# A change to a kernel

A Trainium2 kernel in Tile. Each change is traced through the code before it is run; then its result is given, and at the end why.

## The inputs

From the reference program:

~~~python
D_MODEL = 1024
BATCH = 1
SEQ = 512
DEPTH = 2
A_HEADS = 4
A_HEAD_DIM = 64
A_WIDTH = A_HEADS * 2 * A_HEAD_DIM
Q_BLOCK = 128
B_WIDTH = 512
B_GROUPS = 4
B_GROUP_DIM = B_WIDTH // B_GROUPS
B_CHUNK = 128
C_HEADS = 8
C_HEAD_DIM = 64
C_WIDTH = C_HEADS * C_HEAD_DIM
C_PATTERNS = ((128, 1), (512, 4), (2048, 16))
C_BLOCK = 128
N_BRANCH = 3
BRANCH_WIDTH = 512
IN_COLS = 4 * A_WIDTH + 3 * B_WIDTH + 4 * C_WIDTH + N_BRANCH * D_MODEL
ROPE_THETA = 500000.0
ROPE_FRAC = 4
EPS = 1e-6
kernel_name = 'hybrid_diffattn_sgu_dilated_gated_merge'
_drawn_inputs = setup_inputs
def setup_inputs(seed: int = 0) -> dict:
    key = jax.random.key(seed)
    ks = jax.random.split(key, 16)
    f32 = jnp.float32
    x = jax.random.normal(ks[0], (BATCH, SEQ, D_MODEL), f32)
    positions = jnp.broadcast_to(jnp.arange(SEQ, dtype=jnp.int32)[None, :], (BATCH, SEQ))
    norm_g = 1.0 + 0.05 * jax.random.normal(ks[1], (DEPTH, D_MODEL), f32)
    w_in = jax.random.normal(ks[2], (DEPTH, D_MODEL, IN_COLS), f32) * D_MODEL ** -0.5
    lam_q1 = 0.1 * jax.random.normal(ks[3], (DEPTH, A_HEAD_DIM), f32)
    lam_k1 = 0.1 * jax.random.normal(ks[4], (DEPTH, A_HEAD_DIM), f32)
    lam_q2 = 0.1 * jax.random.normal(ks[5], (DEPTH, A_HEAD_DIM), f32)
    lam_k2 = 0.1 * jax.random.normal(ks[6], (DEPTH, A_HEAD_DIM), f32)
    subln_g = 1.0 + 0.05 * jax.random.normal(ks[7], (DEPTH, 2 * A_HEAD_DIM), f32)
    sgu_ln_g = 1.0 + 0.05 * jax.random.normal(ks[8], (DEPTH, B_WIDTH), f32)
    sgu_ln_b = 0.02 * jax.random.normal(ks[9], (DEPTH, B_WIDTH), f32)
    sgu_w = jax.random.normal(ks[10], (DEPTH, B_GROUPS, B_CHUNK, B_CHUNK), f32) * B_CHUNK ** -0.5
    sgu_b = 1.0 + 0.1 * jax.random.normal(ks[11], (DEPTH, B_GROUPS, B_CHUNK), f32)
    w_branch = jax.random.normal(ks[12], (DEPTH, N_BRANCH, BRANCH_WIDTH, D_MODEL), f32) * BRANCH_WIDTH ** -0.5
    w_out = jax.random.normal(ks[13], (DEPTH, D_MODEL, D_MODEL), f32) * (2.0 * D_MODEL) ** -0.5
    final_g = 1.0 + 0.05 * jax.random.normal(ks[14], (D_MODEL,), f32)
    return {'x': x, 'positions': positions, 'norm_g': norm_g, 'w_in': w_in,
            'lam_q1': lam_q1, 'lam_k1': lam_k1, 'lam_q2': lam_q2, 'lam_k2': lam_k2,
            'subln_g': subln_g, 'sgu_ln_g': sgu_ln_g, 'sgu_ln_b': sgu_ln_b,
            'sgu_w': sgu_w, 'sgu_b': sgu_b, 'w_branch': w_branch, 'w_out': w_out,
            'final_g': final_g}
def setup_inputs(seed=0):
    import zlib
    import numpy as np
    out = dict(_drawn_inputs(seed))
    spreads = {}
    factors = {'lam_q1': 2.984,
     'lam_k1': 3.338,
     'lam_q2': 3.522,
     'subln_g': 4.694,
     'sgu_ln_g': 8.0,
     'sgu_ln_b': 28.677,
     'sgu_b': 2.706}
    for name, (base, spread) in spreads.items():
        noise = np.random.default_rng([zlib.crc32(name.encode()), seed]).standard_normal(out[name].shape)
        drawn = base * np.exp(spread * noise) if base else spread * noise
        out[name] = __import__('jax').numpy.asarray(drawn.astype(out[name].dtype))
    for name, factor in factors.items():
        out[name] = (out[name] * factor).astype(out[name].dtype)
    return out
~~~

## The kernel

This version passes the check below.

~~~python
import math
from functools import partial
from contextlib import ExitStack, contextmanager
import concourse.bass as bass
import concourse.tile as tile
from concourse import mybir
from concourse._compat import with_exitstack
from concourse.masks import make_identity
F32 = mybir.dt.float32
F32R = mybir.dt.float32r
BF16 = mybir.dt.bfloat16
I32 = mybir.dt.int32
AF = mybir.ActivationFunctionType
ALU = mybir.AluOpType
AX = mybir.AxisListType
PSUM = bass.MemoryType.PSUM
P = 128
D = 1024
S = 512
DEPTH = 2
KC = D // P
EPS = 1e-6
BIG = 3.0e38
GELU_C = math.sqrt(2.0 / math.pi)
C_AQ, C_AK, C_AV, C_AZ = 0, 512, 1024, 1536
C_U, C_VB, C_BZ = 2048, 2560, 3072
C_CQ, C_CK, C_CV, C_CZ = 3584, 4096, 4608, 5120
C_GL = 5632
BR_A, BR_B, BR_C = 0, 1, 2
RAWB = 2
PRIO = 300
LOMOD = 5
FIRST_G = 32
FILLS = 25
STEPS = ((0, 1), (2,), (3,))
PAIRS = (("q", 0, "k", 0), ("z", 0, "q", 1), ("k", 1, "z", 1), ("q", 2, "k", 2), ("z", 2, "q", 3), ("k", 3, "z", 3))
NEEDS = ((0,), (1, 2), (3,), (4, 5))
NEEDS_Z = (1, 2, 4, 5)
EIGHT = {("pp", br, i) for br in (BR_A, BR_C) for i in range(6) if (br, i) != (BR_C, 5)}
EIGHT |= {("bz2", 0), ("bz2", 2), ("gl2", BR_B, 0)}
def plan():
    start = [("vb",), ("val", BR_A), ("val", BR_C), ("mix",), ("pp", BR_A, 0)]
    a = [("pp", BR_A, 1), ("pp", BR_A, 2), ("u2", 0)] + [("pp", BR_A, i) for i in range(3, 6)] + [("vbn",), ("u2", 2), ("bz2", 0), ("pp", BR_C, 0)]
    c = [("pp", BR_C, i) for i in range(1, 6)] + [("bz2", 2)]
    gl = [("gl2", n, d) for d in (0, 2, 4, 6) for n in (BR_B, BR_A, BR_C)]
    pb = [("pb", n, d) for d in (0, 2, 4, 6) for n in (BR_B, BR_A, BR_C)]
    end = gl[:1] + [("after", "C"), ("sgu",)] + gl[1:2]
    for i in range(12):
        end += [pb[i], ("pb", pb[i][1], pb[i][2] + 1)] + gl[i + 2 : i + 3]
    return start + a + [("after", "A")] + c + end + [("out",)]
COLS = {BR_A: (C_AQ, C_AK, C_AV, C_AZ), BR_C: (C_CQ, C_CK, C_CV, C_CZ)}
def pair_units(it, a, b):
    return [("T", a), ("T", b)] if it in EIGHT else [("S", a, b)]
def item_units(it):
    kind = it[0]
    if kind in ("vb", "val"):
        c = C_VB if kind == "vb" else C_AV if it[1] == BR_A else C_CV
        return [("M", c, k) for k in range(4)]
    if kind in ("u2", "bz2"):
        c = C_U if kind == "u2" else C_BZ
        return pair_units(it, c + it[1] * P, c + it[1] * P + P)
    if kind == "pp":
        cols = dict(zip("qkvz", COLS[it[1]]))
        a, i, b, j = PAIRS[it[2]]
        c = cols[a] + i * P, cols[b] + j * P
        return pair_units(it, *c)
    if kind == "gl2":
        c = C_GL + it[1] * D + it[2] * P
        return pair_units(it, c, c + P)
    if kind == "pb":
        return [("B", it[1], it[2] // 2)] if it[2] % 2 == 0 else []
    if kind == "out":
        return [("O", e) for e in range(8)]
    return []
GROUPS = [u for it in plan() for u in item_units(it)]
UNITS = [u for g in GROUPS for u in ([("T", g[1]), ("T", g[2])] if g[0] == "S" else [g])]
NU = len(UNITS)
NSLOT = 6
@with_exitstack
def hybrid_kernel(ctx: ExitStack, tc, xT, posr, wpack, tabs, cvec, pvec, rvec, lamv, sguw, outT):
    nc = tc.nc
    V, A, G, T = nc.vector, nc.scalar, nc.gpsimd, nc.tensor
    SE = (G, V, G, G)
    def pool(name, bufs=1, **kw):
        return ctx.enter_context(tc.tile_pool(name=name, bufs=bufs, **kw))
    const = pool("const")
    wp = pool("wp")
    per = pool("per")
    att = pool("att")
    tmp = pool("tmp")
    sm = pool("sm", bufs=4)
    dr = pool("dr", space=bass.MemoryType.DRAM)
    pj_p = pool("pj", bufs=2, space=PSUM)
    s_p = pool("s", bufs=2, space=PSUM)
    to_p = pool("to", bufs=4, space=PSUM)
    def t2k(tag, bufs=2, dt=F32, name=None):
        return tmp.tile([P, S], dt, tag=tag, bufs=bufs, name=name or tag)
    def t4k(tag, bufs, dt=F32, name=None):
        return att.tile([P, 2, S], dt, tag=tag, bufs=bufs, name=name or tag)
    def ps_pj():
        return pj_p.tile([P, S], F32, tag="pj", name="ps_pj")
    def ps_s():
        return s_p.tile([P, S], F32, tag="s", name="ps_s")
    def ps_to():
        return to_p.tile([P, S], F32, tag="to", name="ps_to")
    raws, slots = {}, []
    newest = [None, None]
    @contextmanager
    def behind_weights():
        with tc.issue_after(newest[0]), tc.issue_after(newest[1]):
            yield
    made, used, loaded, split_up = [0], [0], [0], [0]
    def load():
        while loaded[0] < min(split_up[0] + RAWB, NU * DEPTH):
            raws[loaded[0]] = raw = wp.tile([P, 1024], F32, tag="raw", bufs=RAWB, name="raw")
            nc.sync.dma_start(out=raw, in_=wpack[loaded[0]])
            loaded[0] += 1
    def load_half(u, i):
        if i == 0:
            raws[u] = wp.tile([P, 1024], F32, tag="raw", bufs=RAWB, name="raw")
            loaded[0] += 1
        nc.sync.dma_start(out=raws[u][:, i * S : i * S + S], in_=wpack[u, :, i * S : i * S + S])
    def slot(src, dst=None):
        if dst is None:
            made[0] += 1
            hi = wp.tile([P, S], F32R, tag="whi", bufs=NSLOT, name="whi")
            lo = wp.tile([P, S], F32R, tag="wlo", bufs=NSLOT - 1, name="wlo")
        else:
            hi, lo = dst
        on_g = made[0] % LOMOD == 0 and made[0] > FIRST_G
        with tc.high_priority(offset=PRIO):
            newest[0] = A.activation(out=hi, in_=src, func=AF.Copy).ins
            r = (G if on_g else V).tensor_tensor(out=lo, in0=src, in1=hi.bitcast(F32), op=ALU.subtract)
            if not on_g:
                newest[1] = r.ins
        slots.append((hi, lo))
    def weights():
        for l in range(DEPTH):
            for g in GROUPS:
                u = split_up[0]
                load()
                if g[0] == "S":
                    r1, r2 = raws.pop(u), raws.pop(u + 1)
                    a11, a12, a21, a22 = r1[:, :S], r1[:, S:], r2[:, :S], r2[:, S:]
                    t12, t34 = t4k("pr", 2, name="t12"), t4k("pr", 2, name="t34")
                    s1, s2, s3, s4 = t12[:, 0, :], t12[:, 1, :], t34[:, 0, :], t34[:, 1, :]
                    slot(a11)
                    yield
                    slot(a12)
                    yield
                    slot(a22)
                    with tc.high_priority(offset=PRIO):
                        SE[0].tensor_tensor(out=s1, in0=a21, in1=a22, op=ALU.add)
                        SE[1].tensor_tensor(out=s2, in0=s1, in1=a11, op=ALU.subtract)
                        SE[2].tensor_tensor(out=s3, in0=a11, in1=a21, op=ALU.subtract)
                        SE[3].tensor_tensor(out=s4, in0=a12, in1=s2, op=ALU.subtract)
                    split_up[0] += 2
                    load()
                    yield
                    for src in (s2, s3, s1, s4):
                        slot(src)
                        yield
                    continue
                raw = raws.pop(u)
                for i in range(2):
                    dst = None
                    if g[0] == "O" and g[1] >= KC // 2 and l == DEPTH - 1:
                        k = 2 * g[1] + i - KC
                        dst = xh[:, k, :], xl[:, k, :]
                    slot(raw[:, i * S : i * S + S], dst)
                    if i == 1:
                        split_up[0] += 1
                        load()
                    yield
    wgen = weights()
    def ahead(n=NSLOT):
        while made[0] - used[0] < n:
            if next(wgen, 0) == 0:
                return
    def take(n):
        while len(slots) < n:
            next(wgen)
        out = slots[:n]
        del slots[:n]
        return out
    def spent(n):
        used[0] += n
        ahead()
    one = const.tile([P, 1], F32, name="one")
    V.memset(one, 1.0)
    A.activation(out=one, in_=one, func=AF.Copy)
    pv = const.tile([P, 42], F32, name="pv")
    nc.scalar.dma_start(out=pv, in_=pvec)
    ng = pv[:, 0:16].rearrange("p (l k) -> p l k", l=DEPTH)
    fg = pv[:, 16:24]
    ln = pv[:, 26:42].rearrange("p (l i g) -> p l i g", l=DEPTH, i=2)
    cv = const.tile([P, 12], F32, name="cv")
    posi = const.tile([P, 32], I32, name="posi")
    tab = const.tile([P, 2, S], F32, name="tab")
    xh = per.tile([P, KC, S], F32R, name="xh")
    xl = per.tile([P, KC, S], F32R, name="xl")
    mh = per.tile([P, 4, 4, 256], F32R, name="mh")
    ml = per.tile([P, 4, 4, 256], F32R, name="ml")
    class X:
        def __init__(self, first=False):
            self.first = first
            self.h = att.tile([P, KC, S], F32R, tag="vs", name="xuh")
            self.l = []
            self.f = []
            self.ss = t2k("ob", name="ssum")
        def raw(self, kc):
            if kc % 2 == 0:
                self.f.append(t4k(("pth", "ptl")[kc // 4], 3, name="xf"))
            return self.f[kc // 2][:, kc % 2, :]
        def take(self, kc, l):
            xf = self.f[kc // 2][:, kc % 2, :]
            if kc % 2 == 0:
                self.l.append(t4k(("kh", "q")[kc // 4], 2, F32R, name="xul"))
            xl_ = self.l[kc // 2][:, kc % 2, :]
            A.activation(out=self.h[:, kc, :], in_=xf, func=AF.Copy, scale=ng[:, l, kc : kc + 1])
            V.scalar_tensor_tensor(
                out=xl_, in0=xf, scalar=ng[:, l, kc : kc + 1], in1=self.h[:, kc, :].bitcast(F32), op0=ALU.mult,
                op1=ALU.subtract,
            )
            self.square(kc)
        def square(self, kc, c=slice(0, S), part=False):
            xf = self.f[kc // 2][:, kc % 2, c]
            if kc == 0:
                A.activation(out=self.ss[:, c], in_=xf, func=AF.Square)
            else:
                sq = t2k("t1", name="sq")
                A.activation(out=sq[:, c], in_=xf, func=AF.Square)
                if part and kc == KC - 1:
                    self.sq = sq
                    return
                (V if kc == KC - 1 or self.first or c.start else G).tensor_tensor(out=self.ss[:, c], in0=self.ss[:, c], in1=sq[:, c], op=ALU.add)
        def pair(self, kc):
            return self.h[:, kc, :], self.l[kc // 2][:, kc % 2, :]
    x0 = X(True)
    for kc in range(KC):
        nc.sync.dma_start(out=x0.raw(kc), in_=xT[kc])
        if kc < 4:
            load_half(kc // 2, kc % 2)
    ident = const.tile([P, P], F32, name="ident")
    make_identity(nc, ident)
    ones = const.tile([P, P], F32, name="ones")
    V.memset(ones, 1.0)
    mhalf = const.tile([P, 4], F32, name="mhalf")
    V.memset(mhalf, -0.5)
    cosr = const.tile([P, S], F32, name="cosr")
    sinr = const.tile([P, S], F32, name="sinr")
    neglam = const.tile([P, DEPTH], F32, name="neglam")
    sg = const.tile([P, DEPTH], F32, name="sg")
    def tables():
        nc.scalar.dma_start(out=cv, in_=cvec)
        nc.scalar.dma_start(out=posi, in_=posr)
        G.memset(cosr, 1.0)
        G.memset(sinr, 0.0)
        r32 = t2k("ob", name="r32")
        hl = sm.tile([P, 2, 32], F32R, tag="r32", bufs=1, name="r32r")
        t, k = (t2k("sh", name="turn")[:, :320] for _ in range(2))
        ang, turns, kk, sn, nsn, cs, m = (r32[:, 32 * i : 32 * i + 32] for i in range(7))
        M0, M1 = 1.5 * 2.0**23, 1.5 * 2.0**35
        V.tensor_copy(out=ang, in_=posi)
        V.tensor_scalar(out=ang, in0=ang, scalar1=cv[:, 0:1], scalar2=None, op0=ALU.mult)
        V.tensor_copy(out=hl[:, 0, :], in_=ang)
        V.tensor_tensor(out=hl[:, 1, :], in0=ang, in1=hl[:, 0, :].bitcast(F32), op=ALU.subtract)
        def frac(t, k, mg):
            G.tensor_scalar(out=k, in0=t, scalar1=mg, scalar2=mg, op0=ALU.add, op1=ALU.subtract)
            G.tensor_tensor(out=t, in0=t, in1=k, op=ALU.subtract)
        G.tensor_tensor(
            out=t.rearrange("p (a j c) -> p a j c", a=2, j=5),
            in0=hl.bitcast(F32).unsqueeze(2).to_broadcast([P, 2, 5, 32]),
            in1=cv[:, 2:12].rearrange("p (a j) -> p a j", a=2).unsqueeze(3).to_broadcast([P, 2, 5, 32]), op=ALU.mult,
        )
        frac(t, k, M1)
        frac(t, k, M0)
        V.tensor_reduce(out=turns, in_=t.rearrange("p (i c) -> p c i", i=10), axis=AX.X, op=ALU.add)
        frac(turns, kk, M0)
        A.activation(out=sn, in_=turns, func=AF.Sin, scale=2.0 * math.pi)
        G.tensor_scalar(out=nsn, in0=sn, scalar1=-1.0, scalar2=None, op0=ALU.mult)
        V.scalar_tensor_tensor(out=m, in0=turns, scalar=-1.0, in1=turns, op0=ALU.mult, op1=ALU.max)
        A.activation(out=cs, in_=m, func=AF.Sin, scale=-2.0 * math.pi, bias=cv[:, 1:2])
        trig = dr.tile([3, 8, S], F32, name="trig")
        for i, t in enumerate((cs, nsn, sn)):
            nc.sync.dma_start(out=trig[i].rearrange("f (g j) -> (f g) j", j=32), in_=t)
        for b in (0, 64):
            for r in (0, 8):
                nc.sync.dma_start(out=cosr[b + r : b + r + 8, :], in_=trig[0])
                nc.sync.dma_start(out=sinr[b + r : b + r + 8, :], in_=trig[1 + r // 8])
    def lambdas():
        nc.sync.dma_start(out=tab, in_=tabs)
        lam_in = t2k("z", 5, name="lam_in")
        nc.sync.dma_start(out=lam_in, in_=lamv.partition_broadcast(P))
        l4 = lam_in.rearrange("p (l q t d) -> p l q t d", l=DEPTH, q=2, t=2)
        lp = t2k("z", 5, name="lp")
        lpv = lp[:, : DEPTH * 2 * 64].rearrange("p (l q d) -> p l q d", l=DEPTH, q=2)
        le = const.tile([P, DEPTH * 2], F32, name="le")
        lam_init = [0.8 - 0.6 * math.exp(-0.3 * l) for l in range(DEPTH)]
        for l in range(DEPTH):
            V.tensor_tensor(out=lpv[:, l], in0=l4[:, l, :, 0, :], in1=l4[:, l, :, 1, :], op=ALU.mult)
            V.tensor_reduce(out=le[:, 2 * l : 2 * l + 2], in_=lpv[:, l], axis=AX.X, op=ALU.add)
        A.activation(out=le, in_=le, func=AF.Exp)
        for l in range(DEPTH):
            nl = neglam[:, l : l + 1]
            V.tensor_tensor(out=nl, in0=le[:, 2 * l + 1 : 2 * l + 2], in1=le[:, 2 * l : 2 * l + 1], op=ALU.subtract)
            V.tensor_scalar(out=nl, in0=nl, scalar1=-lam_init[l], scalar2=None, op0=ALU.add)
            V.tensor_scalar(
                out=sg[:, l : l + 1], in0=pv[:, 24 + l : 25 + l], scalar1=0.5 * (1.0 - lam_init[l]), scalar2=None,
                op0=ALU.mult,
            )
    tables()
    for kc in range(KC):
        x0.take(kc, 0)
        if kc % 2 == 1:
            ahead(min(NSLOT, kc + 1))
    ahead()
    def rms_sum(sqs):
        n = sqs[0].shape[-1] // P
        ps = ps_s()
        for b in range(n):
            for i, sq in enumerate(sqs):
                T.matmul(
                    ps[:, b : b + 1], lhsT=sq[:, b * P : (b + 1) * P], rhs=ones[:, 0:1], start=i == 0,
                    stop=i == len(sqs) - 1,
                )
        ro = sm.tile([P, 4], F32, tag="ro", name="ro")[:, :n]
        V.tensor_scalar(out=ro, in0=ps[:, :n], scalar1=1.0 / D, scalar2=EPS, op0=ALU.mult, op1=ALU.add)
        rp = sm.tile([P, 4], F32, tag="rp", bufs=2, name="rp")[:, :n]
        G.tensor_tensor(out=rp, in0=ro, in1=mhalf[:, :n], op=ALU.pow)
        return rp
    def rms_spread(rp):
        n = rp.shape[-1]
        dg = t2k("ob", name="dg")[:, : n * P]
        V.tensor_tensor(
            out=dg.rearrange("p (b j) -> p b j", b=n), in0=ident.unsqueeze(1).to_broadcast([P, n, P]),
            in1=rp.unsqueeze(2).to_broadcast([P, n, P]), op=ALU.mult,
        )
        bc = ps_s()[:, : n * P]
        T.matmul(bc, lhsT=ones, rhs=dg, start=True, stop=True)
        return bc
    def mm3(ps, wh, wl, mh, ml, first, last):
        T.matmul(ps, lhsT=wh, rhs=mh, start=first, stop=False)
        T.matmul(ps, lhsT=wh, rhs=ml, start=False, stop=False)
        T.matmul(ps, lhsT=wl, rhs=mh, start=False, stop=last)
    def split(dst_h, dst_l, src, e=V):
        A.activation(out=dst_h, in_=src, func=AF.Copy)
        e.tensor_tensor(out=dst_l, in0=src, in1=dst_h.bitcast(F32), op=ALU.subtract)
    def proj_T(ps, src):
        for i, (wh, wl) in enumerate(take(2)):
            wh, wl = (w.rearrange("p (k c) -> p k c", k=4) for w in (wh, wl))
            for k in range(4):
                kc = 4 * i + k
                mm3(ps, wh[:, k, :], wl[:, k, :], *src(kc), kc == 0, kc == KC - 1)
                if k == 3:
                    spent(1)
                yield 0.65
    def proj_M(banks, src, at):
        for k2 in range(4):
            for i, (wh, wl) in enumerate(take(2)):
                kc = 2 * k2 + i
                mh_, ml_ = src(kc)
                for tb in range(4):
                    ts = slice(tb * P, (tb + 1) * P)
                    T.matmul(banks[tb], lhsT=mh_[:, ts], rhs=wh, start=kc == 0, stop=False)
                    T.matmul(banks[tb], lhsT=ml_[:, ts], rhs=wh, start=False, stop=False)
                    T.matmul(banks[tb], lhsT=mh_[:, ts], rhs=wl, start=False, stop=kc == KC - 1)
                    if tb == 3:
                        spent(1)
                    yield 0.65
                if kc in at:
                    at[kc]()
    def xs(kc):
        return xh[:, kc, :], xl[:, kc, :]
    swap = list(range(8, 16)) + list(range(0, 8)) + list(range(16, 32))
    def rope(z, out):
        sh = t2k("ob", name="rsh")
        V.stream_shuffle(out=sh, in_=z, mask=swap)
        V.tensor_tensor(out=out, in0=z, in1=cosr, op=ALU.mult)
        G.tensor_tensor(out=sh, in0=sh, in1=sinr, op=ALU.mult)
        G.tensor_tensor(out=out, in0=out, in1=sh, op=ALU.add)
        return out
    def silu2(ps, z=None):
        if z is None:
            z = t2k("z", 5)
        th = t2k("z", 5, name="th")
        A.activation(out=th, in_=ps, func=AF.Tanh, scale=0.5)
        V.scalar_tensor_tensor(out=z, in0=th, scalar=1.0, in1=ps, op0=ALU.add, op1=ALU.mult)
        return z
    def gelu2(z, out):
        n = z.shape[-1]
        w = t2k("t1", name="gw")[:, :n]
        th = t2k("z", 5, name="gth")[:, :n]
        A.activation(out=w, in_=z, func=AF.Square)
        V.scalar_tensor_tensor(out=w, in0=w, scalar=1.0 / 0.044715, in1=z, op0=ALU.add, op1=ALU.mult)
        A.activation(out=th, in_=w, func=AF.Tanh, scale=0.044715 * GELU_C)
        V.scalar_tensor_tensor(out=out, in0=th, scalar=1.0, in1=z, op0=ALU.add, op1=ALU.mult)
    HALF = (slice(0, 64), slice(64, 128))
    LT, RT = slice(0, 256), slice(256, 512)
    def mixes(blocks):
        for h in range(2):
            b11, b12, b21, b22 = blocks(h)
            def t2(tag, bufs=2):
                return t2k(tag, bufs, name="tm").rearrange("p (k c) -> p k c", k=2)
            m1, m2, m3, m4 = t2("t1"), t2("ob"), t2("sh"), t2("z", 5)
            V.tensor_tensor(out=m1, in0=b12, in1=b11, op=ALU.subtract)
            G.tensor_tensor(out=m3, in0=b22, in1=b12, op=ALU.subtract)
            V.tensor_tensor(out=m2, in0=b22, in1=m1, op=ALU.subtract)
            G.tensor_tensor(out=m4, in0=b21, in1=m2, op=ALU.subtract)
            for i, m in enumerate((m1, m2, m3, m4)):
                split(mh[:, i, 2 * h : 2 * h + 2, :], ml[:, i, 2 * h : 2 * h + 2, :], m)
    def seven(bank=ps_to):
        def prod(src):
            ((wh, wl),) = take(1)
            wh, wl = (w.rearrange("p (k c) -> p k c", k=4) for w in (wh, wl))
            ps = bank()[:, :256]
            for k in range(4):
                mm3(ps, wh[:, k, :], wl[:, k, :], *src(k), k == 0, k == 3)
                if k == 3:
                    spent(1)
                yield 0.325
            return ps
        def quarter(i, c):
            return lambda k: (xh[:, 4 * i + k, c], xl[:, 4 * i + k, c])
        def mixed(i):
            return lambda k: (mh[:, i, k, :], ml[:, i, k, :])
        z1, z2 = (t2k("z", 5, name="zs") for _ in range(2))
        ea, eb = t2k("sh", name="ea"), t2k("t1", name="eb")
        e1, e2, e3, e4 = ea[:, LT], ea[:, RT], eb[:, LT], eb[:, RT]
        def add(out, ps, o, e=V):
            e.tensor_tensor(out=out, in0=ps, in1=o, op=ALU.add)
        p = yield from prod(quarter(0, LT))
        A.activation(out=e1, in_=p, func=AF.Copy)
        p = yield from prod(quarter(1, LT))
        add(z1[:, LT], p, e1)
        p = yield from prod(mixed(3))
        A.activation(out=z2[:, LT], in_=p, func=AF.Copy)
        p = yield from prod(mixed(1))
        add(e2, p, e1)
        p = yield from prod(mixed(2))
        add(e3, p, e2)
        add(z2[:, LT], z2[:, LT], e3, G)
        p = yield from prod(mixed(0))
        add(e4, p, e2)
        add(z2[:, RT], p, e3)
        p = yield from prod(quarter(1, RT))
        add(z1[:, RT], p, e4)
        return z1, z2
    def layer(l, xu, parts):
        last = l == DEPTH - 1
        done = set()
        qk = {}
        val = {}
        mg = []
        yhl = {}
        ny = {}
        sgu, norm = {}, {}
        def new_y(name="yf"):
            return att.tile([P, 4, S], F32, tag="yf", bufs=3, name=name)
        def i_vb():
            sgu["vb"] = vb = new_y("vb")
            sgu["uz"] = [t4k(t, 3, name="uz") for t in ("pth", "ptl")]
            st = sm.tile([P, 4, 6], F32, tag="st", bufs=1, name="st")
            def norm_sum():
                norm["rst"] = rms_sum([xu.ss])
            def spread():
                bc = rms_spread(norm["rst"])
                norm["rbc"] = rbc = t2k("sh", name="rbc")
                A.activation(out=rbc, in_=bc, func=AF.Copy)
            banks = [ps_to() for _ in range(4)]
            yield from proj_M(banks, xu.pair, {1: norm_sum, 4: spread})
            mv = sm.tile([P, 4, 2], F32, tag="mv", bufs=1, name="mv")
            rv = sm.tile([P, 4, 1], F32, tag="rv", bufs=1, name="rv")
            sgu["norm"] = st, mv, rv
            for tb in range(4):
                A.activation(out=vb[:, tb, :], in_=banks[tb], func=AF.Copy, scale=norm["rst"][:, tb : tb + 1])
        def prepare(kc):
            xsc = xu.f[kc // 2][:, kc % 2, :]
            st, mv, rv = sgu["norm"]
            tb = kc // 2
            o = sgu["vb"][:, tb, :]
            with behind_weights():
                V.scalar_tensor_tensor(
                    out=xsc, in0=xsc, scalar=ng[:, l, kc : kc + 1], in1=norm["rbc"], op0=ALU.mult, op1=ALU.mult
                )
                if kc % 2:
                    gelu2(o, o)
                    V.bn_stats(out=st[:, tb, :], in_=o)
                    V.bn_aggr(out=mv[:, tb, :], in_=st[:, tb : tb + 1, :])
                if kc == KC - 1:
                    V.tensor_scalar(out=rv, in0=mv[:, :, 1:2], scalar1=4.0 * EPS, scalar2=None, op0=ALU.add)
                    G.tensor_tensor(out=rv[:, :, 0], in0=rv[:, :, 0], in1=mhalf, op=ALU.pow)
        def split_x(kc):
            with behind_weights():
                split(xh[:, kc, :], xl[:, kc, :], xu.f[kc // 2][:, kc % 2, :])
                if l == 0 and kc == KC - 1:
                    lambdas()
        def i_mix():
            def blocks(h):
                a, b = xu.f[h], xu.f[2 + h]
                return a[:, :, LT], a[:, :, RT], b[:, :, LT], b[:, :, RT]
            with behind_weights():
                mixes(blocks)
            return
            yield
        def pair(it, use, bank=ps_pj):
            if it not in EIGHT:
                z = yield from seven(bank)
            for i in range(2):
                if it in EIGHT:
                    ps = ps_pj()
                    yield from proj_T(ps, xs)
                    use(i, ps, False)
                else:
                    use(i, z[i], True)
        def i_after(name):
            while name not in done:
                yield 1e6
        def i_u2(g):
            yield from pair(("u2", g), lambda i, z, own: gelu2(z, sgu["uz"][g // 2][:, i, :]))
        def i_vbn():
            vb = sgu["vb"]
            _, mv, rv = sgu["norm"]
            nb = sm.tile([P, 4], F32, tag="nb", bufs=1, name="nb")
            V.scalar_tensor_tensor(out=nb, in0=mv[:, :, 0], scalar=-1.0, in1=rv[:, :, 0], op0=ALU.mult, op1=ALU.mult)
            for tb in range(4):
                A.activation(
                    out=vb[:, tb, :], in_=vb[:, tb, :], func=AF.Identity, scale=rv[:, tb, :], bias=nb[:, tb : tb + 1]
                )
            return
            yield
        def i_bz2(g):
            def use(i, z, own):
                uz = sgu["uz"][g // 2][:, i, :]
                G.tensor_tensor(out=uz, in0=uz, in1=silu2(z, z if own else None), op=ALU.mult)
            yield from pair(("bz2", g), use)
        def i_sgu():
            vb, uz = sgu["vb"], sgu["uz"]
            sgw = [att.tile([P, S], F32, tag="kl", bufs=2, name="sgw") for _ in range(2)]
            nc.scalar.dma_start(out=sgw[0], in_=rvec[l : l + 1, :].partition_broadcast(P))
            nc.scalar.dma_start(out=sgw[1], in_=sguw[l])
            t = att.tile([P, 2, 4, S], F32R, tag="vs", name="yB")
            yhl[BR_B] = [[t[:, 0, 0:2], t[:, 0, 2:4]], [t[:, 1, 0:2], t[:, 1, 2:4]]]
            wc = sgw[1].rearrange("p (g t) -> p g t", g=4)
            G.affine_select(
                out=wc, in_=wc, pattern=[[0, 4], [1, P]], base=0, channel_multiplier=-1, compare_op=ALU.is_ge,
                fill=0.0,
            )
            pw = ps_s()
            T.matmul(pw, lhsT=ones, rhs=sgw[1], start=True, stop=True)
            add = t2k("t1", name="add")
            for g in range(4):
                gs = slice(g * P, (g + 1) * P)
                V.scalar_tensor_tensor(
                    out=add[:, gs], in0=pw[:, gs], scalar=ln[:, l, 1, g : g + 1], in1=sgw[0][:, gs], op0=ALU.mult,
                    op1=ALU.add,
                )
            yield 0.9
            for g in range(4):
                pm = ps_s()
                for tb in range(4):
                    T.matmul(
                        pm[:, tb * P : (tb + 1) * P], lhsT=vb[:, tb, g * P : (g + 1) * P],
                        rhs=wc[:, g, :], start=True, stop=True,
                    )
                ob = t2k("ob")
                V.scalar_tensor_tensor(
                    out=ob.rearrange("p (n t) -> p n t", n=4), in0=pm.rearrange("p (n t) -> p n t", n=4),
                    scalar=ln[:, l, 0, g : g + 1],
                    in1=add[:, g * P : (g + 1) * P].unsqueeze(1).to_broadcast([P, 4, P]), op0=ALU.mult, op1=ALU.add,
                )
                V.scalar_tensor_tensor(
                    out=ob, in0=ob, scalar=0.25, in1=uz[g // 2][:, g % 2, :], op0=ALU.mult, op1=ALU.mult
                )
                split(yhl[BR_B][0][g // 2][:, g % 2, :], yhl[BR_B][1][g // 2][:, g % 2, :], ob)
                yield 0.9
        def i_val(br):
            if br == BR_A:
                val[br] = v = new_y("va")
                banks = [ps_pj(), ps_pj(), ps_s(), ps_s()]
                yield from proj_M(banks, xu.pair, {kc: partial(prepare, kc) for kc in range(KC)})
                for tb in range(4):
                    A.activation(
                        out=v[:, tb, :], in_=banks[tb], func=AF.Copy, scale=norm["rst"][:, tb : tb + 1]
                    )
                return
            banks = [ps_to() for _ in range(4)]
            yield from proj_M(banks, xu.pair, {kc: partial(split_x, kc) for kc in range(KC)})
            val[br] = v = att.tile([P, 4, 8, P], F32R, tag="vs", name="vs")
            for tb in range(4):
                p8 = banks[tb].rearrange("p (h e) -> p h e", h=8)
                r, o = norm["rst"][:, tb : tb + 1], v[:, tb]
                A.activation(out=o[:, :, 0:64], in_=p8, func=AF.Copy, scale=r)
                V.scalar_tensor_tensor(
                    out=o[:, :, 64:128], in0=p8, scalar=r, in1=o[:, :, 0:64].bitcast(F32), op0=ALU.mult,
                    op1=ALU.subtract,
                )
        def i_pp(br, i):
            def use(n, ps, own):
                kind, h = PAIRS[i][2 * n : 2 * n + 2]
                if kind == "z":
                    qk[br, h, "z"] = silu2(ps, ps if own else None)
                    return
                t1 = rope(ps, ps if own else t2k("z", 5, name="t1"))
                hl = qk[br, h, kind] = t4k("q" if kind == "q" else "kh", 2, F32R, name=kind)
                split(hl[:, 0, :], hl[:, 1, :], t1)
            yield from pair(("pp", br, i), use, ps_to if (br, i) == (BR_A, 0) else ps_pj)
        gth, acc = {}, {}
        def i_gl2(n, d):
            def use(i, z, own):
                th = z if own else t2k("z", 5, name="gth")
                A.activation(out=th, in_=z, func=AF.Tanh, scale=0.5)
                gth[n, d + i] = th
            yield from pair(("gl2", n, d), use, ps_pj if (n, d) in ((BR_B, 0), (BR_A, 0)) else ps_to)
        def take_y(n):
            tags = ("kh", "q") if n == BR_A else ("pth", "ptl")
            hl = [[t4k(t, 2 if n == BR_A else 3, F32R, name="y") for _ in range(2)] for t in tags]
            yhl[n] = hl
            for h in range(4):
                split(hl[0][h // 2][:, h % 2, :], hl[1][h // 2][:, h % 2, :], ny[n][:, h, :])
        wbs = {}
        def i_pb(n, d):
            if d == 0 and n != BR_B:
                take_y(n)
            if d % 2 == 0:
                wbs[0] = take(2)
            wh, wl = (w.rearrange("p (k c) -> p k c", k=4) for w in wbs[0][d % 2])
            pb = ps_pj()
            yh, yl = yhl[n]
            for kc in range(4):
                k = kc // 2, kc % 2
                mm3(pb, wh[:, kc, :], wl[:, kc, :], yh[k[0]][:, k[1], :], yl[k[0]][:, k[1], :], kc == 0, kc == 3)
                if kc == 3:
                    spent(1)
                yield 0.65
            th = gth.pop((n, d))
            if n == BR_B:
                acc[d] = t2k("ob", name="acc")
                V.scalar_tensor_tensor(out=acc[d], in0=th, scalar=1.0, in1=pb, op0=ALU.add, op1=ALU.mult)
                return
            V.scalar_tensor_tensor(out=th, in0=th, scalar=1.0, in1=pb, op0=ALU.add, op1=ALU.mult)
            G.tensor_tensor(out=acc[d], in0=acc[d], in1=th, op=ALU.add)
            if n == BR_C:
                if d % 2 == 0:
                    if d < 6:
                        t = att.tile([P, 2, 2, S], F32R, tag="yf", bufs=3, name="mg")
                        mg.append((t[:, 0], t[:, 1]))
                    else:
                        mg.append((t4k("pth", 3, F32R, name="mgh"), t4k("ptl", 3, F32R, name="mgl")))
                split(mg[-1][0][:, d % 2, :], mg[-1][1][:, d % 2, :], acc.pop(d))
        xn = [None]
        def merged(kc):
            return mg[kc // 2][0][:, kc % 2, :], mg[kc // 2][1][:, kc % 2, :]
        def i_out():
            xn[0] = x_ = X()
            held = {}
            todo = [(e, slice(0, S)) for e in range(KC // 2 if last else KC)]
            if last:
                todo += [(e, c) for c in (LT, RT) for e in range(KC // 2, KC)]
            for e, c in todo:
                xr = t2k("sh", name="xr")[:, c]
                nc.scalar.dma_start(out=xr, in_=(xT[e, :, c] if l == 0 else x1d[e, :, c]))
                ps = ps_to()[:, c]
                if not last or e < KC // 2:
                    yield from proj_T(ps, merged)
                else:
                    if c is LT:
                        held[e] = take(2)
                    for i, (wh, wl) in enumerate(held[e]):
                        wh, wl = (w.rearrange("p (k c) -> p k c", k=4) for w in (wh, wl))
                        for k in range(4):
                            kc = 4 * i + k
                            mh, ml = merged(kc)
                            mm3(ps, wh[:, k, :], wl[:, k, :], mh[:, c], ml[:, c], kc == 0, kc == KC - 1)
                            yield 0.325
                xf = (x_.raw(e) if c.start == 0 else x_.f[e // 2][:, e % 2, :])[:, c]
                V.scalar_tensor_tensor(out=xf, in0=ps, scalar=0.5, in1=xr, op0=ALU.mult, op1=ALU.add)
                if last:
                    x_.square(e, c, True)
                else:
                    x_.take(e, l + 1)
                    nc.sync.dma_start(out=x1d[e], in_=xf)
                if c is RT and e == KC // 2:
                    final(LT)
            if last:
                final(RT)
        def final(c):
            x_ = xn[0]
            bc = rms_spread(rms_sum([x_.ss[:, c], x_.sq[:, c]]))
            for e in range(KC):
                xf = x_.f[e // 2][:, e % 2, c]
                V.scalar_tensor_tensor(out=xf, in0=xf, scalar=fg[:, e : e + 1], in1=bc, op0=ALU.mult, op1=ALU.mult)
                (nc.sync, nc.scalar)[e % 2].dma_start(out=outT[e, :, c], in_=xf)
        fns = {
            "vb": i_vb, "mix": i_mix, "vbn": i_vbn, "after": i_after, "u2": i_u2, "bz2": i_bz2, "sgu": i_sgu, "val": i_val, "pp": i_pp, "gl2": i_gl2, "pb": i_pb, "out": i_out,
        }
        def dense(items):
            for it in items:
                yield from fns[it[0]](*it[1:])
                done.add(it)
        late, ons = [], []
        def scores(br, h, step, r0=None):
            q, k = qk[br, h, "q"], qk[br, h, "k"]
            pss = [ps_s() for _ in range(2)]
            at, w0 = {}, 0
            for i in step:
                at[i] = slice(w0, w0 + (i + 1) * P)
                w0 = at[i].stop
            for i in step:
                qs = slice(i * P, (i + 1) * P)
                W = (i + 1) * P
                for t, (a, b) in enumerate(((0, 0), (0, 1), (1, 0))):
                    for m in range(2):
                        T.matmul(
                            pss[m][:, at[i]], lhsT=q[HALF[m], a, qs], rhs=k[HALF[m], b, :W], start=t == 0, stop=t == 2
                        )
            pr = t4k("pr", 2)
            rds = {}
            for i in step:
                W = (i + 1) * P
                nm = sm.tile([P, 2], F32, tag="nm", name="nm")
                den = sm.tile([P, 2], F32, tag="den", name="den")
                for m in range(2):
                    o = pr[:, m, at[i]]
                    V.tensor_tensor_reduce(
                        out=o, in0=pss[m][:, at[i]], in1=tab[:, 0 if br == BR_A else 1, S - W :], op0=ALU.add,
                        op1=ALU.min, scale=-0.125, scalar=BIG, accum_out=nm[:, m : m + 1],
                    )
                    A.activation(
                        out=o, in_=o, func=AF.Exp, scale=-1.0, bias=nm[:, m : m + 1], accum_out=den[:, m : m + 1],
                    )
                rds[i] = rd = sm.tile([P, 2], F32, tag="rd", name="rd") if r0 is None else r0[:, i, :]
                V.reciprocal(out=rd, in_=den)
                if br == BR_A:
                    c = sm.tile([P, 1], F32, tag="c", name="c")
                    V.tensor_scalar(
                        out=c, in0=den[:, 0:1], scalar1=rd[:, 1:2], scalar2=neglam[:, l : l + 1], op0=ALU.mult,
                        op1=ALU.mult,
                    )
                    V.scalar_tensor_tensor(
                        out=pr[:, 0, at[i]], in0=pr[:, 1, at[i]], scalar=c, in1=pr[:, 0, at[i]], op0=ALU.mult,
                        op1=ALU.add,
                    )
                else:
                    for m in range(2):
                        o = pr[:, m, at[i]]
                        A.activation(out=o, in_=o, func=AF.Copy, scale=rd[:, m : m + 1])
            return {i: (pr[:, :, at[i]], rds[i]) for i in step}
        def transposed(pr, m, i):
            pt = ps_to().rearrange("p (j q) -> p j q", j=4)
            for j in range(i + 1):
                T.transpose(pt[:, j, :], pr[:, m, j * P : (j + 1) * P], ident)
            return pt[:, : i + 1, :]
        def attention_a(fill):
            v = val[BR_A]
            yf = new_y()
            ny[BR_A] = yf
            prev = None
            for n in range(13):
                cur = None
                if n < 12:
                    h, step = n // 3, STEPS[n % 3]
                    need(*(("pp", BR_A, i_) for i_ in NEEDS[h]))
                    if n % 3 == 0:
                        po = ps_to().rearrange("p (i e) -> p i e", i=4)
                        r0 = sm.tile([P, 4, 2], F32, tag="r0", bufs=2, name="r0")
                        so = sm.tile([P, 4], F32, tag="so", bufs=2, name="so")
                    cur = (h, scores(BR_A, h, step, r0), po, r0, so)
                    fill()
                if prev is not None:
                    h, prs, po_, r0_, so_ = prev
                    pTs = {}
                    for i, (pr, rd) in prs.items():
                        pt = transposed(pr, 0, i)
                        pTs[i] = pT = att.tile([P, 4, P], F32, tag="pth", bufs=3, name="pT")
                        A.activation(out=pT[:, : i + 1, :], in_=pt, func=AF.Copy)
                    if late and 0 not in prs:
                        late.pop(0)()
                    fill()
                    for i, pT in pTs.items():
                        for j in range(i + 1):
                            T.matmul(
                                po_[:, i, :], lhsT=pT[:, j, :], rhs=v[:, j, h * P : (h + 1) * P], start=j == 0,
                                stop=j == i,
                            )
                        junk = tmp.tile([P, P], BF16, tag="junk", bufs=1, name="junk")
                        A.activation(
                            out=junk, in_=po_[:, i, :], func=AF.Square, scale=r0_[:, i, 0:1],
                            accum_out=so_[:, i : i + 1],
                        )
                    if 3 in prs:
                        G.tensor_scalar(out=so_, in0=so_, scalar1=1.0 / P, scalar2=EPS, op0=ALU.mult, op1=ALU.add)
                        G.tensor_tensor(out=so_, in0=so_, in1=mhalf, op=ALU.pow)
                        G.tensor_tensor(out=so_, in0=so_, in1=r0_[:, :, 0], op=ALU.mult)
                        def scaled(po_=po_, r0_=so_):
                            on = t2k("ob", name="on").rearrange("p (i e) -> p i e", i=4)
                            V.tensor_tensor(
                                out=on, in0=po_, in1=r0_.unsqueeze(2).to_broadcast([P, 4, P]), op=ALU.mult
                            )
                            return on
                        def finish(h=h):
                            on = ons.pop()
                            need(("pp", BR_A, NEEDS_Z[h]))
                            pt = ps_to()
                            for b in range(4):
                                T.transpose(pt[:, b * P : (b + 1) * P], on[:, b, :], ident)
                            V.scalar_tensor_tensor(
                                out=yf[:, h, :], in0=pt, scalar=sg[:, l : l + 1], in1=qk[BR_A, h, "z"], op0=ALU.mult,
                                op1=ALU.mult,
                            )
                        late.extend((lambda: ons.append(scaled()), finish))
                prev = cur
            fill()
        def attention_c(fill):
            yf = new_y()
            ny[BR_C] = yf
            prev = None
            for n in range(13):
                cur = None
                if n < 12:
                    h, step = n // 3, STEPS[n % 3]
                    need(*(("pp", BR_C, i_) for i_ in NEEDS[h]))
                    if n % 3 == 0:
                        po = [ps_to() for _ in range(2)]
                    if n % 3 < 2:
                        pts = []
                        for m in range(2):
                            ph = att.tile([P, 4, 256], F32R, tag="pth", bufs=3, name="pth")
                            pl = att.tile([P, 4, 256], F32R, tag="ptl", bufs=3, name="ptl")
                            for t in (ph, pl):
                                G.memset(t[:, step[0] + 1, 0:P].bitcast(F32), 0.0)
                            pts.append((ph, pl))
                    cur = (h, scores(BR_C, h, step), po, pts)
                    fill()
                if late:
                    late.pop(0)()
                if prev is not None:
                    h, prs, po_, pts_ = prev
                    for m in range(2):
                        for i, (pr, _) in prs.items():
                            pt = transposed(pr, m, i)
                            o = slice((i % 2) * P, (i % 2 + 1) * P)
                            split(pts_[m][0][:, : i + 1, o], pts_[m][1][:, : i + 1, o], pt)
                        fill(0.5)
                    i = max(prs)
                    if i % 2:
                        need(("val", BR_C))
                        v = val[BR_C]
                        c = slice((i - 1) * P, (i + 1) * P)
                        for m in range(2):
                            for j in range(i + 1):
                                for s_, pt in enumerate(pts_[m]):
                                    T.matmul(
                                        po_[m][:, c], lhsT=v[:, j, 2 * h + m, :], rhs=pt[:, j, :],
                                        start=j + s_ == 0, stop=j == i and s_ == 1,
                                    )
                    if i == 3:
                        need(("pp", BR_C, NEEDS_Z[h]))
                        ob = t2k("ob")
                        for m in range(2):
                            A.activation(out=ob[HALF[m]], in_=po_[m][64:128], func=AF.Copy)
                            V.tensor_tensor(out=ob[HALF[m]], in0=po_[m][0:64], in1=ob[HALF[m]], op=ALU.add)
                        V.scalar_tensor_tensor(
                            out=yf[:, h, :], in0=ob, scalar=0.5, in1=qk[BR_C, h, "z"], op0=ALU.mult, op1=ALU.mult
                        )
                prev = cur
        stream = dense(parts)
        debt = [0.0]
        def pull():
            return next(stream, None)
        def need(*its):
            for it in its:
                while it not in done:
                    debt[0] -= pull()
        def run(fn, budget, name):
            debt[0] = 0.0
            def fill(w=1.0):
                debt[0] += budget / FILLS * w
                while debt[0] > 0:
                    debt[0] -= pull()
            fn(fill)
            done.add(name)
        def cost(first, after):
            flat = {"vbn": 0.0}
            items = parts[parts.index(first) + 1 : parts.index(after)]
            return sum(flat.get(it[0], 10.4 if it in EIGHT else 9.1) for it in items)
        need(("pp", BR_A, 0))
        run(attention_a, cost(("pp", BR_A, 0), ("after", "A")), "A")
        run(attention_c, cost(("after", "A"), ("after", "C")), "C")
        while pull() is not None:
            pass
        return xn[0]
    x1d = dr.tile([KC, P, S], F32, name="x1d")
    x = x0
    for l in range(DEPTH):
        x = layer(l, x, plan())
def _tables():
    import numpy as np
    q = np.arange(P)[:, None] + (S - P)
    k = np.arange(S)[None, :]
    delta = q - k
    causal = np.where(delta >= 0, 0.0, -BIG)
    count = (delta <= 128).astype(int) + (delta % 4 == 0) + (delta % 16 == 0)
    count = np.where(delta >= 0, count, 0)
    logc = np.where(count > 0, 8.0 * np.log(np.maximum(count, 1)), -BIG)
    tabs = np.stack([causal, logc], axis=1).astype(np.float32)
    cvec = np.zeros((P, 12), np.float32)
    rest = 0.15915494309189533576888376337251436203445964574
    for j in range(5):
        e = math.floor(math.log2(abs(rest)))
        q = math.floor(rest * 2.0 ** (11 - e)) * 2.0 ** (e - 11)
        cvec[:, 2 + j] = cvec[:, 7 + j] = q
        rest -= q
    cvec[:, 0] = np.repeat(500000.0 ** (-np.arange(8) * 2.0 / 16.0), 16).astype(np.float32)
    cvec[:, 1] = np.float32(math.pi / 2.0)
    return np.ascontiguousarray(tabs), cvec
def _pack(i):
    import numpy as np
    i = {k: np.asarray(v) for k, v in i.items()}
    w = np.empty((DEPTH * NU, P, 1024), np.float32)
    for l in range(DEPTH):
        wi = i["w_in"][l].reshape(KC, P, -1)
        wb = i["w_branch"][l].reshape(3, 4, P, 4, 2, P)
        wo = i["w_out"][l].reshape(KC, P, KC, P)
        for n, u in enumerate(UNITS):
            if u[0] == "T":
                a = wi[:, :, u[1] : u[1] + P].transpose(1, 0, 2)
            elif u[0] == "M":
                a = wi[2 * u[2] : 2 * u[2] + 2, :, u[1] : u[1] + 512].transpose(1, 0, 2)
            elif u[0] == "B":
                a = wb[u[1], :, :, u[2]].transpose(1, 2, 0, 3)
            else:
                a = wo[:, :, u[1]].transpose(1, 0, 2)
            w[l * NU + n] = a.reshape(P, 1024)
    tabs, cvec = _tables()
    pvec = np.concatenate(
        [
            i["norm_g"].reshape(DEPTH * KC, P).T,
            i["final_g"].reshape(KC, P).T,
            i["subln_g"].T,
            np.stack([i["sgu_ln_g"], i["sgu_ln_b"]], axis=1).reshape(DEPTH * 2 * 4, P).T,
        ],
        axis=1,
    )
    rvec = i["sgu_b"].reshape(DEPTH, S)
    lamv = np.stack([i["lam_q1"], i["lam_k1"], i["lam_q2"], i["lam_k2"]], axis=1).reshape(1, -1)
    sguw = i["sgu_w"].transpose(0, 3, 1, 2).reshape(DEPTH, P, S)
    c = np.ascontiguousarray
    return {
        "in_xT": c(i["x"].reshape(S, D).T).reshape(KC, P, S),
        "in_posr": c(np.tile(i["positions"].reshape(16, 32), (8, 1))),
        "in_wpack": w,
        "in_tabs": tabs,
        "in_cvec": cvec,
        "in_pvec": c(pvec),
        "in_rvec": c(rvec),
        "in_lamv": c(lamv),
        "in_sguw": c(sguw),
    }
def kernel(**inputs):
    import numpy as _np
    import concourse.bacc as _bacc
    import concourse.tile as _tile
    from concourse.bass_utils import run_bass_kernel_spmd as _run
    nc = _bacc.Bacc("TRN2", target_bir_lowering=False, num_devices=1, dynamic_dma_scratch_size=1024)
    arrays = _pack(inputs)
    args = [
        nc.dram_tensor(name, a.shape, mybir.dt.from_np(a.dtype), kind="ExternalInput").ap()
        for name, a in arrays.items()
    ]
    args.append(nc.dram_tensor("out_0", (KC, P, S), F32, kind="ExternalOutput").ap())
    with _tile.TileContext(nc, schedule_with_timeline_sim=True) as tc:
        hybrid_kernel(tc, *args)
    r = _run(nc, [arrays], core_ids=[0])
    got = _np.asarray(r.results[0]["out_0"]).reshape(D, S)
    return _np.ascontiguousarray(got.T).reshape(1, S, D)
~~~

## The check

Each version is built for the chip and then run in the instruction-level simulator with its race detector on. The run must end, and the outputs must be finite and agree with the reference within bounds. A version can fail by a data race, a semaphore race, a deadlock, NaN or inf, wrong values, a read of memory that it has not written, or a refusal by the build. The simulator fills memory that was never written with NaN and refuses most reads of bytes that still belong to an earlier tile. Tile gives a tile its slot at its first write; tiles of one tag take their slots in the order in which the code first writes them, while other ready work may be reordered; a deadlock over slots is found when the kernel is built. The race detector takes semaphore waits and drains, with what follows from them, as order. Queue order serves between TensorE's matmuls and transposes, except in the row-tile case below; on another engine it does not order a compute instruction's write after an earlier compute instruction's read, whatever the distance. It also counts as data races, when nothing orders them, two engines on one PSUM bank and 32-partition quadrant, reads included; two matmuls from different row tiles of one tiling mode into one bank and quadrant; and two Pool instructions in which different Q7 cores both read or both write the same 16 partitions, the cores being counted from each operand's start partition. A wait on an engine's compute instruction covers its earlier compute instructions. Most reads of SBUF or PSUM bytes last written under another tensor's name are refused, padding included.

## Change 1, to the kernel above

~~~diff
--- before.py
+++ after.py
@@ -14,6 +14,7 @@
 ALU = mybir.AluOpType
 AX = mybir.AxisListType
 PSUM = bass.MemoryType.PSUM
+ORDER = mybir.DependencyInfo(mybir.DependencyClass.NoSync, mybir.DependencyReason.DATA)
 P = 128
 D = 1024
 S = 512
@@ -76,6 +77,16 @@
 UNITS = [u for g in GROUPS for u in ([("T", g[1]), ("T", g[2])] if g[0] == "S" else [g])]
 NU = len(UNITS)
 NSLOT = 6
+class Behind:
+    def __init__(self, tc, eng, newest, n):
+        self.tc, self.eng, self.newest, self.n = tc, eng, newest, n
+    def __getattr__(self, name):
+        fn = getattr(self.eng, name)
+        def issue(*a, **k):
+            r = fn(*a, **k)
+            self.tc.add_manual_dep(r.ins, self.newest[self.n].name, ORDER, reason="behind the weights")
+            return r
+        return issue
 @with_exitstack
 def hybrid_kernel(ctx: ExitStack, tc, xT, posr, wpack, tabs, cvec, pvec, rvec, lamv, sguw, outT):
     nc = tc.nc
@@ -120,7 +131,7 @@
             raws[u] = wp.tile([P, 1024], F32, tag="raw", bufs=RAWB, name="raw")
             loaded[0] += 1
         nc.sync.dma_start(out=raws[u][:, i * S : i * S + S], in_=wpack[u, :, i * S : i * S + S])
-    def slot(src, dst=None):
+    def slot(src, dst=None, plain=True):
         if dst is None:
             made[0] += 1
             hi = wp.tile([P, S], F32R, tag="whi", bufs=NSLOT, name="whi")
@@ -129,10 +140,12 @@
             hi, lo = dst
         on_g = made[0] % LOMOD == 0 and made[0] > FIRST_G
         with tc.high_priority(offset=PRIO):
-            newest[0] = A.activation(out=hi, in_=src, func=AF.Copy).ins
-            r = (G if on_g else V).tensor_tensor(out=lo, in0=src, in1=hi.bitcast(F32), op=ALU.subtract)
-            if not on_g:
-                newest[1] = r.ins
+            a = nc.scalar.activation(out=hi, in_=src, func=AF.Copy).ins
+            r = (G if on_g else nc.vector).tensor_tensor(out=lo, in0=src, in1=hi.bitcast(F32), op=ALU.subtract)
+            if plain:
+                newest[0] = a
+                if not on_g:
+                    newest[1] = r.ins
         slots.append((hi, lo))
     def weights():
         for l in range(DEPTH):
@@ -158,7 +171,7 @@
                     load()
                     yield
                     for src in (s2, s3, s1, s4):
-                        slot(src)
+                        slot(src, plain=False)
                         yield
                     continue
                 raw = raws.pop(u)
@@ -890,6 +903,7 @@
         while pull() is not None:
             pass
         return xn[0]
+    V, A = Behind(tc, nc.vector, newest, 1), Behind(tc, nc.scalar, newest, 0)
     x1d = dr.tile([KC, P, S], F32, name="x1d")
     x = x0
     for l in range(DEPTH):
~~~

### Trace

1. The diff, hunk by hunk.
 - `ORDER`: a NoSync/DATA dependency constant.
 - `class Behind`: wraps an engine. Each call issues the instruction, then records an edge from it to `newest[n]` through `add_manual_dep`.
 - `slot(src, dst=None, plain=True)`: same tiles, `whi` with 6 buffers and `wlo` with 5.
 - Body of `slot`: it uses raw `nc.scalar` and `nc.vector`, and `newest` moves only when `plain`.
 - S groups: the splits of s2, s3, s1, s4 pass `plain=False`.
 - Before the layer loop, `V, A` are rebound to `Behind` objects. No tile, bank, shape or index changes.

2. Which instructions take the edge? `V` and `A` are locals of `hybrid_kernel` read by closures, so all helpers called from `layer` see the wrappers. Bound earlier, and therefore raw, are `SE = (G, V, G, G)` and the default `e=V` of `split`. `tables()` and layer 0's `x0.take` run before the rebinding. Every other call made through `V` or `A` in `layer` is ordered behind that engine's newest plain weight split. `newest` is filled by the `ahead` calls before the loop, so `.name` is never taken of None.

3. Is the edge's direction right? The argument order is (from, to.name), and the new instruction is `from`. That is the sense of `issue_after`, whose edge goes to `ins` from the later instruction. `behind_weights` regions now record the edge twice; the printed lines show no objection to that, and whether the builder minds is not printed.

4. Does every wrapped call return an object with `.ins`? `slot` itself reads `.ins` from `activation` and `tensor_tensor`. The other builders used are of the same family (`stream_shuffle`, `bn_stats`, `tensor_tensor_reduce`, `reciprocal`). DMAs go through `nc.scalar` directly. Nothing further decides it here.

5. When can the newest split itself run? `ahead()` keeps `made - used` at 6. `whi` has 6 buffers, so the newest `hi` needs only a weight already spent. `wlo` has `NSLOT - 1` = 5: with six unspent weights w0..w5, `lo` of w5 waits until the last matmul reading `lo` of w0, and that matmul is traced later. So a Vector instruction X placed behind `lo` of w5 waits for all of w0's matmuls. The question at each evacuation becomes: do w0's matmuls need X?

6. An ordinary projection in `pj`. Its evacuation waits at most for the next weight's matmuls, which after a `proj_T` go to the other of the two banks. That bank was emptied by an evacuation whose own condition is at most the present projection's weights. The chain runs backward and ends, so no cycle.

7. A `seven`: product n's evacuation waits for product n+1, which takes the other bank, emptied by evacuation n-1. It also ends. The s2..s4 splits wait on `pr` slots that attention shares; `plain=False` keeps `newest` off those.

8. `vb`, `val` A and `val` C. The `vb` and `val` A evacuations are `A.activation` only, hence behind a `hi`, which has its sixth buffer. `val` C has Vector evacuations of four `to` banks, but the following weights belong to `pp` A 0, an EIGHT item using `ps_pj`. No cycle there.

9. From `pb` to `out`: after `pb` (C,7) the newest `lo` waits for O(0) first half, which reads `merged(0..3)`, from d = 0..3. Those were formed earlier, so the Vector work of d = 7 is not needed by it. Closed.

10. The seam from layer 0 to layer 1. `i_out` takes one `ps_to()` per e, four buffers in all. At e = 7, `proj_T` executes `spent(1)` for O(7) second half and then the code traces `V.scalar_tensor_tensor(out=xf, in0=ps, ...)`. That is X.

11. Which weights are ahead then? Layer 0's slots: `vb` and two `val` 24; `pp` A 6×4 = 24; `pp` C 5×4+7 = 27; `u2` 14; `bz2` 8; `gl2` 4+11×7 = 81; `pb` 24; `out` 16. The sum is 218. With used = 218, `ahead()` makes 219..224, which are layer 1's `vb` kc 0..5, all plain M groups.

12. Is number 224 on Vector? `on_g` needs `made[0] % LOMOD == 0`; 224 % 5 = 4, so it is on Vector, and `newest[1]` is `lo` of 224. The five `wlo` buffers hold 219..223. So `lo` 224 waits for the release of `lo` 219, layer 1's kc 0.

13. What releases `lo` 219? In `proj_M`, kc 0 runs `T.matmul(banks[tb], lhsT=mh_[:, ts], rhs=wl, ...)` for tb = 0..3. `banks = [ps_to() for _ in range(4)]` needs all four `to` buffers live at once, for the accumulation runs to kc 7. One of those buffers is the bank of out e = 7, which is released only by its reader X.

14. The circle: X is behind `lo` 224 on Vector; `lo` 224 waits for a `wlo` buffer from 219; 219's matmul for the last bank waits for e = 7's `to` buffer; that buffer waits for X. `high_priority` cannot help, since `lo` 224 has no slot. Could another `to` buffer be free instead? No: the tag has four and `vb` needs four.

15. Was this present before? There X carried no edge, so it could issue before `lo` 224 and the circle was open. `behind_weights` covered `prepare`, `split_x` and `mixes` only, whose results the next weight's matmuls do not need.

16. Remaining: the last layer's splits into `xh`/`xl` use no `wlo` buffer, and their earlier readers are all traced. No added operand breaks an engine rule.

17. Weighing: the edges add order only, so races, NaN and wrong values are not expected. The cycle at the layer seam follows from slot counts alone, on any schedule, and should be met when the scheduler allocates slots during the build. The forecast is a deadlock.

Verdict before the run: it deadlocks (chance of passing: 4 in 100).

### Result

The version deadlocked.

~~~text
DeadlockException: Deadlock detected!
Tile raw_6120 (needed by I-6121, InstDMACopy from kernel.py::127) is waiting for a slot of tag 'raw' (without tag= or offset=, a tile's tag is its name) of pool 'wp' (bufs=2); all of that tag's slots are held by raw_6030, raw_6074.
Tile wlo_6117 (needed by I-6119, InstTensorTensor from kernel.py::144) is waiting for a slot of tag 'wlo' (without tag= or offset=, a tile's tag is its name) of pool 'wp' (bufs=5); all of that tag's slots are held by wlo_6011, wlo_6027, wlo_6055, wlo_6071, wlo_6101.
Tile whi_6149 (needed by I-6151, InstActivation from kernel.py::143) is waiting for a slot of tag 'whi' (without tag= or offset=, a tile's tag is its name) of pool 'wp' (bufs=6); all of that tag's slots are held by whi_6010, whi_6026, whi_6054, whi_6070, whi_6100, whi_6116.
Tile ps_to_6136 (needed by I-6146, InstMatmult from kernel.py::378) is waiting for a slot of tag 'to' of pool 'to' (bufs=4); all of that tag's slots are held by ps_to_6087, ps_to_6133, ps_to_6134, ps_to_6135.
If the tiles on a line above must be live at the same time, raise bufs= for their tag or give some of them another tag.
  line 986, in kernel: with _tile.TileContext(nc, schedule_with_timeline_sim=True) as tc:
~~~

## Trying a fix

Step 14 found it: `wlo_6117` is weight 224, its five holders 219 to 223; `ps_to_6136` is the last `vb` bank, and `ps_to_6087` is out e = 7's. The repair frees that bank's only reader from the edge, leaving all other wrapped calls ordered.

~~~diff
--- before.py
+++ after.py
@@ -688,5 +688,5 @@
                             yield 0.325
                 xf = (x_.raw(e) if c.start == 0 else x_.f[e // 2][:, e % 2, :])[:, c]
-                V.scalar_tensor_tensor(out=xf, in0=ps, scalar=0.5, in1=xr, op0=ALU.mult, op1=ALU.add)
+                nc.vector.scalar_tensor_tensor(out=xf, in0=ps, scalar=0.5, in1=xr, op0=ALU.mult, op1=ALU.add)
                 if last:
                     x_.square(e, c, True)
~~~

The bank of e = 7 now waits only for its matmuls and `xr`, so weight 219 can be consumed and `lo` 224 gets its slot. `take` for e = 7 stays behind the weights, but only later chunks need it. No tile or space is added. The risk is a second circle in layer 1, where weights fall differently between Vector and Pool: 218 is 3 modulo 5. The matching windows passed in layer 0, so a pass is likelier. Chance of passing: 80 in 100.

The patched version passed the check.

The run confirms that exempting this evacuation opens the circle in the build and simulator; it was not run on a chip. The patch cures the fault but drops the order of all 20 such instructions over both layers, while by the code only layer 0's e = 7 needed the exemption. `bufs=NSLOT - 1` for `wlo` is another place. "only later chunks need it" is not exact: `norm_sum`, after kc 1, reads `xu.ss`, which that `take` completes.

## Why change 1 failed

The rule that decides the case comes from the code and the message: an instruction ordered behind a split that lacks a slot cannot free what that slot needs.

On a chip. The build stops while the instructions are being ordered, so no program exists and nothing reaches a chip.

The trace in hindsight. The forecast was right. Steps 10 to 14 decided it and hold. The sum 24+24+27+14+8+81+24+16 = 218 recounts, and 224 % 5 = 4 puts that `lo` on Vector. Step 15 holds too: after `split_x(7)` the next weight reads `xs` 0 to 3 only. Step 7 is too broad: products 0 and 2 of a `seven` are evacuated by `A.activation`, which is behind a `hi` and waits for no later product, and since `newest` skips the splits with `plain=False`, some of its Vector evacuations do not wait for one either. Its finding of no circle there is not harmed. The result settles step 3's doubt: the builder accepted the doubled edges and went on to ordering, and the patched version keeps them. The seams of steps 8 and 9 built in the patched version, and so did step 16's `xh`/`xl` splits. Step 4 took it only by family that the other builders return an object with `.ins`; the tracing ran to its end without such an error, which bears it out.

To carry over. When an order edge puts an instruction behind the first write of a prefetched tile, check whether that tile already has a slot or must wait for one. If it waits, follow the slot's last readers, above all across a layer seam where one item takes every bank of a PSUM tag, to see whether they need the ordered instruction.
